# A change to a kernel

A Trainium2 kernel in raw Bass. Each change is traced through the code before it is run; then its result is given, and at the end why.

## The inputs

From the reference program:

~~~python
D_MODEL = 1024
BATCH = 1
SEQ = 256
DEPTH = 2
DEC_BATCH = 8
DEC_SEQ = 4
PAST_LEN = 1024
PAGE_SIZE = 128
HEAD_DIM = 64
ROT_DIM = HEAD_DIM // 4
ROPE_THETA = 500000.0
NORM_EPS = 1e-6
SCALE = HEAD_DIM ** -0.5
NEG_INF = -1e30
TINY = 1e-30
FORCE = 1e9
DIL_PATTERNS = ((128, 1), (512, 4), (2048, 16))
N_DIL = len(DIL_PATTERNS)
A_HEADS = 8
A_KV = 2
A_REP = A_HEADS // A_KV
A_WIDTH = A_HEADS * HEAD_DIM
A_QBLOCK = 128
B_WIDTH = D_MODEL // 2
CONV_W = 3
C_HEADS = 8
C_KV = 2
C_REP = C_HEADS // C_KV
C_WIDTH = C_HEADS * HEAD_DIM
CMP_LEN = 32
CMP_STRIDE = 16
CMP_HIDDEN = 2 * HEAD_DIM
SLC_BLOCK = 64
SLC_TOP = 16
WIN_C = 512
BAND = 128
C_QBLOCK = 64
N_NSA_ROWS = 4
N_BRANCH = 3
IN_NAMES = tuple(n for n, _ in IN_SPLITS)
IN_OFFSETS = tuple(int(v) for v in np.cumsum([w for _, w in IN_SPLITS])[:-1])
N_IN = sum(w for _, w in IN_SPLITS)
kernel_name = 'hybrid_dilated_conv_nsa_decoder_step'
~~~

The reference program's inputs, by name, type and shape:

~~~text
x_prompt: float32 [1, 256, 1024]
x_sample: float32 [8, 4, 1024]
cache_dil1_kv: float32 [2, 8, 128, 2, 2, 64]
cache_dil4_kv: float32 [2, 8, 512, 2, 2, 64]
cache_dil16_kv: float32 [2, 8, 1024, 2, 2, 64]
cache_win_kv: float32 [2, 8, 512, 2, 2, 64]
state_conv: float32 [2, 8, 2, 512]
cache_nsa_kv: float32 [2, 80, 128, 4, 2, 64]
page_table: int32 [8, 8]
norm_g: float32 [2, 1024]
w_in: float32 [2, 1024, 9752]
conv_w: float32 [2, 3, 512]
cmp_pe_k: float32 [2, 32, 64]
cmp_pe_v: float32 [2, 32, 64]
cmp_wk1: float32 [2, 2048, 128]
cmp_wk2: float32 [2, 128, 64]
cmp_wv1: float32 [2, 2048, 128]
cmp_wv2: float32 [2, 128, 64]
w_up_a: float32 [2, 512, 1024]
w_up_b: float32 [2, 512, 1024]
w_up_c: float32 [2, 512, 1024]
w_out: float32 [2, 1024, 1024]
final_norm_g: float32 [1024]
~~~

## The kernel

This version passes the check below. Parts that the changes do not touch are left out, as marked.

~~~python
import concourse.bass as bass
from concourse import mybir
import collections
import itertools
import numpy as np
FP32 = mybir.dt.float32
BF16 = mybir.dt.bfloat16
I32 = mybir.dt.int32
R32 = mybir.dt.float32r
ALU = mybir.AluOpType
ACT = mybir.ActivationFunctionType
AX = mybir.AxisListType
P = 128
D_MODEL = 1024
KT = D_MODEL // P
DEPTH = 2
SEQ = 256
REQ = 8
NEW = 4
NS = REQ * NEW
T = SEQ + NS
# ... lines 22 to 25 left out
PAST = 1024
PAGE = 128
PAGES = PAST // PAGE
HD = 64
HALF_ROT = 8
THETA = 500000.0
KV = 2
REP = 4
# ... lines 34 to 39 left out
CMP_LEN, CMP_STRIDE, SLC = 32, 16, 64
# ... lines 41 to 43 left out
NCS = (PAST - CMP_LEN) // CMP_STRIDE + 1
NBLK = PAST // SLC
# ... lines 46 to 48 left out
HB = 2
RB = REQ // HB
PARTS = (P, P, NS)
TOK0 = (0, P, 2 * P)
G_TOK = 7
KEYED = ("d1", "d4", "d16", "win", "slc")
# ... lines 55 to 57 left out
A_TYPES = ("d1", "d4", "d16")
STEP = 4
CLASS = SEQ // STEP
A_KEYS = SEQ + 2 * CLASS
FILLS_BANK = (("A", 0, REP - 1), ("A", 1, REP - 1), ("C", 1, REP - 1))
TILES = [("k", t) for t in KEYED] + [("cmp", 0), ("cmp", 1)] + [("q", t, r) for t in range(4) for r in range(REP)] + \
        [("v", t) for t in KEYED]
V_SLC = TILES.index(("v", "slc"))
V_FIRST, K_SLC = TILES.index(("v", "d1")), TILES.index(("k", "slc"))
# ... lines 67 to 79 left out
    at, out = 0, {}
# ... lines 81 to 85 left out
    layer = 0
def of_layer(key, layer):
    return (Now.layer if layer is None else layer, key)
class Signal:
    def __init__(self, nc, name, keys, by=1):
        self.sem, self.by, self.name = nc.alloc_semaphore(name), by, name
# ... lines 92 to 94 left out
    def inc(self, key, layer=None):
        self.raised += 1
        assert self.place[of_layer(key, layer)] == self.raised, (self.name, key)
        return self.sem, self.by
    def at(self, key, layer=None):
        return self.sem, self.by * self.place[of_layer(key, layer)]
class Ring:
# ... lines 102 to 108 left out
        self.slot, self.nth, self.fills, self.last = {}, {}, {}, {}
# ... lines 110 to 118 left out
    def buf(self, key, layer=None):
        return self.slot[of_layer(key, layer)]
    def fill(self, key, layer=None):
        return self.full[self.buf(key, layer)], self.by
    def is_full(self, key, layer=None):
        return self.full[self.buf(key, layer)], self.by * self.fills[of_layer(key, layer)]
    def release(self, key):
        k = of_layer(key, None)
        assert k not in self.released, k
        self.released.add(k)
        return self.free[self.slot[k]], 1
    def is_free(self, key):
        return self.free[self.buf(key)], self.nth[of_layer(key, None)] - 1
    def is_used(self, key, layer=None):
# ... lines 133 to 135 left out
def wait(eng, sem_value):
    if sem_value[1] > 0:
        eng.wait_ge(*sem_value)
def by_class(z):
    lead = " ".join("pqr"[0:len(z.shape) - 1])
    return z.rearrange(f"{lead} (m c) -> {lead} c m", c=STEP)
# ... lines 142 to 181 left out
        for kind, z in (("nround", i - 1), ("nlow", i - 2), ("norm", i)):
# ... lines 183 to 276 left out
    for layer in range(DEPTH):
# ... lines 278 to 285 left out
def trunk_program(nc, a, o):
# ... lines 287 to 296 left out
    def sb(name, shape, dt=FP32):
        place[name] = row_end[0]
        n = int(np.prod(shape[1:])) * (2 if dt == BF16 else 4)
        row_end[0] += -(-n // 32) * 32
        return nc.alloc_sbuf_tensor_at(name, shape, dt, offset=SBUF_BASE + place[name])
# ... lines 302 to 304 left out
    gT = sb("gT", [P, DEPTH + 1, KT])
    ones = sb("ones", [P, P])
    ident = sb("ident", [P, P])
    identb = sb("identb", [P, P], BF16)
    masks = sb("masks", [P, NMASK], BF16)
    rot_c = sb("rot_c", [P, T])
    rot_s = sb("rot_s", [P, T])
# ... lines 312 to 318 stand in the diff
    row_kv = sb("row_kv", [P, KV])
    n_pads = sb("n_pads", [P, 2])
    row_some = sb("row_some", [P, 1])
    number = sb("number", [P, NBLK])
    page_no = sb("page_no", [1, REQ * PAGES], I32)
    xnT = sb("xnT", [P, KT, T])
    sb("xnT_high", [P, KT, T])
    xnT_high, xnT_low = rounded("xnT_high", [P, KT, T]), rounded("xnT", [P, KT, T])
# ... lines 327 to 331 left out
    v_new, v_stack = kvp[0:NS, 3968:3968 + VW], kvp[0:3 * NS, 3968:3968 + P]
# ... lines 333 to 338 left out
    g_rows = old[:, 2180:2180 + P]
    g_hid, g_hidp, g_hidt = [old[:, 2820 + 64 * i:2820 + 64 * i + 2 * KV * NCP] for i in range(3)]
    w_gc = sb("w_gc", [P, KT, 32])
    gct = sb("gct", [P, 3, 24])
# ... lines 343 to 348 stand in the diff
    qTC = sb("qTC", [P, REP, SEQ])
    kT = sb("kT", [P, NK, SEQ])
    ktf = kT[:, :, :].rearrange("p t n -> p (t n)")
    kcr, kct = ktf[:, 0:256], ktf[:, 256:512]
    kTn = sb("kTn", [P, NK, NS])
# ... lines 354 to 357 left out
    qblk = sb("qblk", [P, 4, HB, P])
# ... lines 359 to 394 left out
    page_high = [qTC_high[:, :], rounded("tanh", [P, 4 * T], "_pages")[:, 0:1024]]
    raw_k = [oT[1][:, 0:4, :], prod[:, :].unsqueeze(1)]
    w2 = sb("w2", [P, 2, HD])
# ... lines 398 to 404 stand in the diff
    rn, eps = col(0, 3), col(3)
    rn_class, rn_tile = col(44, STEP), col(48, 2)
    mx = [col(8 + 4 * s, 4) for s in range(2)]
# ... lines 408 to 413 left out
    sg_all = col(124, 2 * 3).rearrange("p (h b) -> p h b", h=HB)
    sg = [sg_all[:, h, :] for h in range(HB)]
    scoef = col(132, 8)
    impt, impv = col(140, 17), col(157, 16)
    least, which, hitv, dropv = col(173), col(174), col(176, 16), col(192, 16)
    sgt = sb("sgt", [P, HB, 3, HEADS])
    ps = [nc.alloc_psum_tensor(f"bank{i}", [P, 512], FP32) for i in range(8)]
# ... lines 421 to 423 left out
    for layer, s in ALL:
# ... lines 425 to 445 left out
    PJ = Ring(nc, "proj_bank", pj_keys, 2)
    TR = Ring(nc, "turn_bank", tr_keys, 2)
# ... lines 448 to 450 left out
    pj = lambda k: ps[PJ.buf(k)]
    tr = lambda k: ps[2 + TR.buf(k)]
# ... lines 453 to 460 left out
    for hb in range(HB):
# ... lines 462 to 509 left out
    both = lambda *key: [key + (h,) for h in range(2)]
# ... lines 511 to 523 left out
        hb, kind, bp, lh = piece
# ... lines 525 to 527 left out
    def piece_rows(z, piece):
        _, _, bp, lh = piece
        rows = z[:, 2048 * bp:2048 * (bp + 1)].rearrange("p (m n) -> p m n", m=16)
# ... lines 531 to 535 left out
    sig = lambda name, keys, by=1: Signal(nc, name, layered(keys), by)
    layer_in = sig("layer_in", ["all"], 16 * 5)
    w1_in = sig("w1_in", ["all"], 16)
# ... lines 539 to 543 left out
    normed = sig("normed", of("norm"))
    norm_rounded = sig("norm_rounded", of("nround"))
    xn_split = sig("xn_split", range(KT))
    high_done = Signal(nc, "weights_rounded", all_of("round"))
    split_done = Signal(nc, "weights_split", all_of("split"))
    o_split = sig("outputs_split", list(range(3)))
# ... lines 550 to 555 stand in the diff
    expd = sig("probs_ready", UNITS)
    weighed = sig("weights_ready", [u for u in UNITS if u[0] == "C"])
    a_scaled = sig("mixer_a_probs_scaled", [u for u in UNITS if u[0] == "A"])
    c_scaled = sig("mixer_c_probs_scaled", [u for u in UNITS if u[0] == "C"])
    cmp_scaled = sig("cmp_probs_scaled", [0, 1])
    HIDDEN = [s[0:4] for s in of("ghidt", "hid") if s[0] == "ghidt" or s[4] == 1]
    PIECES = [s[1:] for s in of("hid")]
    half_done = sig("half_of_hidden_done", [z for z in PIECES if z[3] == 0])
    pages_rounded, pages_split = sig("pages_rounded", PIECES), sig("pages_split", PIECES)
    w1_rounded, w1_split = (sig(n, [s[1:] for s in of("wround")]) for n in ("w1_rounded", "w1_split"))
    hid_tanh = sig("hidden_tanh", HIDDEN)
    hid_done = sig("hidden_ready", HIDDEN)
    zeroed = sig("blocks_zeroed", ["all"])
    kc_done = sig("kc_roped", ["p", 0, 1])
    cexpd = sig("cmp_probs_ready", [0, 1])
    smaxed = sig("row_max_ready", [s[1:] for s in of("sexp")])
# ... lines 572 to 590 left out
    set_up, y_ready, y_out = [nc.alloc_semaphore(n) for n in ("set_up", "y_ready", "y_out")]
# ... lines 592 to 597 left out
        before = tanhs[i - 4]
# ... lines 599 to 608 left out
        before = PTR.before(key)
        return pt_used(*before) if before else (None, 0)
    def big_used(layer, key):
        kind = key[0]
# ... lines 613 to 624 left out
        kind, which, hb, h = key
# ... lines 626 to 654 left out
        kind, which, hb, h = key
# ... lines 656 to 667 left out
    with nc.Block() as block:
        @block.sync
        def _(sp):
# ... lines 671 to 693 left out
            for layer in LAYERS:
# ... lines 695 to 703 left out
                for key in loads:
# ... lines 705 to 751 left out
                    if kind == "tok":
                        while layer_loads:
                            sp.dma_start(*layer_loads.pop(0)).then_inc(layer_in.sem, 16)
                    if key == ("feat", 5):
                        sp.wait_ge(*SC.is_full(("score", ("A", 1, REP - 1), KV - 1)))
                        sp.dma_start(long[:, :], a["w1"][layer]).then_inc(*w1_in.inc("all"))
# ... lines 758 to 769 left out
        def _(pool):
# ... lines 771 to 778 left out
            for layer, s in ALL:
# ... lines 780 to 788 left out
                elif k == "pairs":
                    pool.wait_ge(*PJ.is_used(("proj", TILES.index(("cmp", 1)))))
# ... lines 791 to 806 left out
                elif k == "pages":
                    if s[1] == 1:
                        pool.wait_ge(*u_state.at("all"))
# ... lines 810 to 816 left out
        def _(pe):
            mm = nc.tensor.matmul
            def precise(out, lhs, rhs, n, weights, quarter, ready=None):
                pe.wait_ge(*split_done.at(("split", weights, quarter)))
                for c in range(n):
# ... lines 822 to 824 left out
                    for i, (l, r) in enumerate(((lh, rh), (lh, rl), (ll, rh))):
                        last = mm(out, l, r, start=(c == 0 and i == 0), stop=(c == n - 1 and i == 2))
# ... lines 827 to 830 left out
            def transposes(key, parts):
                wait(pe, TR.is_free(key))
                for i, (out, in_) in enumerate(parts):
                    n = in_.shape[0]
                    last = nc.tensor.transpose(out, in_, ident[0:n, 0:n])
                last.then_inc(*TR.fill(key))
            for layer, s in ALL:
# ... lines 838 to 844 stand in the diff
                        mm(tr(s)[:, 0:T], ones[:, :], total[:, 0:T], start=True, stop=True).then_inc(*TR.fill(s))
                        continue
                    pe.wait_ge(*summed.at(("square", KT - 2)))
                    for n, part in enumerate((total, squared_x[(KT - 1) % 2])):
                        if n:
                            pe.wait_ge(*squared.at(("square", KT - 1)))
                        for tt in range(3):
                            last = mm(tr(s)[:, tt:tt + 1], part[:, P * tt:P * (tt + 1)], ones[:, 0:1],
                                      start=(n == 0 and tt == 0), stop=(n == 1), skip_group_check=True)
                    last.then_inc(*TR.fill(s))
                elif k == "rnt":
                    pe.wait_ge(*inverted.at(("root",)))
                    pe.wait_ge(const_in, 16 * len(CONSTS))
                    ordered = by_class(rnB[0:1, 0:SEQ])
                    wait(pe, TR.is_free(s))
                    for c in range(STEP):
# ... lines 861 to 865 left out
                elif k == "spread":
                    pe.wait_ge(*inverted.at(("root",)))
                    wait(pe, TR.is_free(s))
# ... lines 869 to 872 left out
                elif k == "proj":
                    g, q4 = divmod(s[1], 4)
                    wait(pe, PJ.is_free(s))
                    wh, wl = parts_of(("tok", g), q4)
                    if (layer, s[1]) == (0, 0):
                        for h in range(2):
                            tiles = range(4 * h, 4 * h + 4)
                            pe.wait_ge(*(high_done.at(("round", ("tok", 0), 0)) if h else (first_rounded, 1)))
                            for c in tiles:
                                pe.wait_ge(*x_split.at(("start", c)))
                                for z in (xg_high, xg_low):
                                    mm(pj(s)[:, 0:T], wh[:, c, :], z[:, c, :], start=(c == 0 and z is xg_high), stop=False)
                            pe.wait_ge(*(split_done.at(("split", ("tok", 0), 0)) if h else (first_split, 1)))
                            for c in tiles:
                                last = mm(pj(s)[:, 0:T], wl[:, c, :], xg_high[:, c, :], start=False, stop=(c == KT - 1))
                        last.then_inc(*PJ.fill(s))
                        continue
                    precise(pj(s)[:, 0:T], lambda c: (wh[:, c, :], wl[:, c, :]),
                            lambda c: (xg_high[:, c, :], xg_low[:, c, :]), KT, ("tok", g), q4,
# ... lines 892 to 904 stand in the diff
                    if layer == 0:
                        pe.wait_ge(late_in, 16 * len(LATE))
                    wait(pe, TR.is_free(s))
                    for tt in range(3):
                        last = mm(tr(s)[0:PARTS[tt], 32 * tt:32 * tt + 24], gcT[:, TOK0[tt]:TOK0[tt] + PARTS[tt]],
                                  group_sum[:, :], start=True, stop=True, skip_group_check=True)
                    last.then_inc(*TR.fill(s))
                elif k == "vturn":
                    j = s[1]
                    for i in [V_SLC] if j == 0 else range(V_FIRST + 2, V_FIRST + 4):
                        pe.wait_ge(*PJ.is_used(("proj", i)))
                    if j == 0:
# ... lines 917 to 938 stand in the diff
                            lambda c: (xnT_high[:, c, :], xnT_low[:, c, :]), KT, item, q4).then_inc(*PJ.fill(s))
                elif k == "score":
                    u = s[1]
# ... lines 942 to 945 left out
                    for g in range(KV):
                        wait(pe, SC.is_free(s + (g,)))
                    head_rows = [slice(HD * g, HD * (g + 1)) for g in range(KV)]
                    if br == "A":
                        for t in range(3):
                            for h in range(2):
                                mine = slice(P * qt + CLASS * h, P * qt + CLASS * (h + 1))
                                cols = slice(SEQ + CLASS * (t - 1), SEQ + CLASS * t) if t else slice(0, SEQ)
                                for g, rows in enumerate(head_rows):
# ... lines 955 to 974 left out
                elif k == "pv":
# ... lines 976 to 980 left out
                    if r == 0:
                        wait(pe, O.is_free(okey))
# ... lines 983 to 997 left out
                elif k == "ghid":
                    pe.wait_ge(*w1_in.at("all"))
                    pe.wait_ge(*paired.at("all"))
                    wait(pe, PJ.is_free(s))
# ... lines 1002 to 1011 left out
                elif k == "gkc":
                    pe.wait_ge(*hid_done.at(("ghidt",)))
                    wait(pe, PJ.is_free(s))
# ... lines 1015 to 1021 left out
                elif k == "gates":
                    pe.wait_ge(*TR.is_used(("gct",)))
                    wait(pe, PJ.is_free(s))
                    for hb in range(HB):
                        last = mm(pj(s)[:, 32 * hb:32 * hb + 24], pick[:, hb, :], gct[0:NS, 2, :], start=True, stop=True,
                                  skip_group_check=True)
                    last.then_inc(*PJ.fill(s))
                elif k == "cscore":
                    qt = s[1]
                    wait(pe, SC.is_free(s))
                    pe.wait_ge(*kc_done.at("p"))
                    m0, m1 = MASK["cmp%d" % qt]
                    mm(sc(s)[:, 0:256], identb[:, :], masks[:, m0:m1], start=True, stop=False,
                       skip_group_check=True)
                    both = sc(s)[:, 0:256].rearrange("p (g r n) -> p r g n", g=KV, r=REP)
# ... lines 1037 to 1056 left out
                elif k == "hid":
                    _, hb, kind, bp, lh = s
                    key = s[0:4]
                    if lh == 0:
                        wait(pe, PJ.is_free(key))
# ... lines 1062 to 1075 left out
                elif k == "kc":
                    pe.wait_ge(*hid_done.at(("hid", s[1], 0, 1)))
                    wait(pe, TR.is_free(s))
# ... lines 1079 to 1082 left out
                elif k == "vc":
                    pe.wait_ge(*hid_done.at(("hid", s[1], 1, 1)))
                    wait(pe, PJ.is_free(s))
# ... lines 1086 to 1091 left out
                elif k == "sscore":
                    _, hb, what = s
                    wait(pe, SC.is_free(s))
# ... lines 1095 to 1120 left out
                    elif what == "cmp":
                        pe.wait_ge(*kc_done.at(hb))
                        for b in range(RB):
                            last = add(bank[32 * b:32 * (b + 1), 0:NCS], q(3, b), kcT[hb][:, b, 0:NCS])
                    else:
# ... lines 1126 to 1129 left out
                        for b in range(RB):
                            last = mm(bank[32 * b:32 * (b + 1), :].rearrange("p (g n) -> p g n", g=4),
                                      q(3, b), pgb(("slc", 0, hb))[:, b, 4 * z:4 * z + 4, :], start=True, stop=True)
                    last.then_inc(*SC.fill(s))
                elif k == "cmpt":
                    hb = s[1]
                    pe.wait_ge(*cnormed.at(hb))
                    transposes(s, [(tr(s)[0:NCS, 0:P], srow[:, S_CMP:S_CMP + NCS])])
                elif k == "imp":
# ... lines 1139 to 1145 stand in the diff
                    pe.wait_ge(*PJ.is_used(("imp", hb)))
                    wait(pe, ring_for(s).is_free(s))
                    mm(bank_for(s)[:, 0:NBLK + 1], same_q[:, :], impt, start=True, stop=True).then_inc(*ring_for(s).fill(s))
                elif k == "sturn":
# ... lines 1150 to 1154 left out
                    for c0, n in parts:
                        outs.append((tr(s)[0:n, at:at + P], srow[:, c0:c0 + n]))
                        at += P
                    transposes(s, outs)
                elif k == "spv":
                    _, hb, what = s
                    okey, pkey = ("o", "s", hb), ("sturn", hb, what)
                    if what == "d4":
                        wait(pe, O.is_free(okey))
                    pe.wait_ge(*pt_full(pkey))
                    pt, out = ptb(pkey), ob(okey)
                    if what in ("d4", "mix"):
# ... lines 1167 to 1169 left out
                        for c in range(n):
                            for b in range(RB):
                                last = mm(out[32 * b:32 * (b + 1), 0:P], pt[:, P * c + 32 * b:P * c + 32 * (b + 1)],
                                          vals[:, b, c0 + c, :], start=(what == "d4" and c == 0), stop=False,
                                          skip_group_check=True)
                    elif what == "anew":
                        pe.wait_ge(*v_stacked.at("all"))
# ... lines 1177 to 1208 left out
                elif k == "gate":
                    _, fh, i, q4 = s
                    wait(pe, PJ.is_free(s))
# ... lines 1212 to 1215 left out
                elif k == "up":
                    _, fh, i, q4 = s
                    pe.wait_ge(*o_split.at(i))
                    wait(pe, PJ.is_free(s))
                    wh, wl = parts_of(("up", fh, i), q4)
                    precise(pj(s)[:, 0:T], lambda c: (wh[:, c, :], wl[:, c, :]),
                            lambda c: (oT_high[i][:, c, :], oT_low[i][:, c, :]), WT, ("up", fh, i), q4)\
                        .then_inc(*PJ.fill(s))
                elif k == "down":
                    _, nh, q4 = s
                    wait(pe, PJ.is_free(s))
                    wh, wl = parts_of(("down", nh), q4)
                    precise(pj(s)[:, 0:T], lambda c: (wh[:, c, :], wl[:, c, :]),
                            lambda c: (m_high[c], m_low[c]), KT, ("down", nh), q4,
                            lambda c: merged.at((c // 4, 2, c % 4))).then_inc(*PJ.fill(s))
        @block.scalar
# ... lines 1232 to 1238 stand in the diff
                if k == "start":
                    i = s[1]
                    if i == 0:
# ... lines 1242 to 1248 left out
                    f(xg_high[:, i, :] if layer < DEPTH else xg[:, i, :], x[:, i, :], ACT.Identity,
                      scale=gT[:, layer, i:i + 1]).then_inc(*x_rounded.inc(s))
# ... lines 1251 to 1257 left out
                elif k == "root":
                    act.wait_ge(*TR.is_full(s))
                    dst, src = (rnB, tr(s)[:, 0:T]) if layer < DEPTH else (rn, tr(s)[:, 0:3])
                    f(dst, src, ACT.Sqrt, bias=eps, scale=1.0 / D_MODEL).then_inc(*TR.release(s))
                elif k == "rnt":
                    act.wait_ge(*TR.is_full(s))
                    f(rn[:, 0:2], tr(s)[:, 0:2], ACT.Copy)
                    f(rn_class, tr(s)[:, 3:3 + STEP], ACT.Copy)
                    for h in range(2):
                        rows = slice(CLASS * h, CLASS * (h + 1))
                        f(rn_tile[rows, :], tr(s)[rows, 3 + h:3 + STEP:2], ACT.Copy)
                    f(rn[0:NS, 2:3], tr(s)[0:NS, 2:3], ACT.Copy).then_inc(*TR.release(s))
                elif k == "nround":
                    act.wait_ge(*normed.at(("norm", s[1])))
                    f(xnT_high[:, s[1], :], xnT[:, s[1], :], ACT.Copy).then_inc(*norm_rounded.inc(s))
                elif k == "proj" and TILES[s[1]][0] != "cmp":
                    i = s[1]
                    act.wait_ge(*PJ.is_full(s))
                    kind = TILES[i][0]
                    if TILES[i] in RAW_AFTER:
# ... lines 1278 to 1283 stand in the diff
                    j = s[1]
                    if j == 0:
                        slc = slice(VCOL["slc"], VCOL["slc"] + P)
                        for tt, n in enumerate(PARTS):
                            last = f(v_prompt[:, tt, slc] if tt < 2 else v_new[:, slc], tr(s)[0:n, P * tt:P * (tt + 1)],
                                     ACT.Identity, scale=rn[0:n, tt:tt + 1])
                        last.then_inc(*TR.release(s))
                    else:
                        if j < 3:
                            factors = [rn_tile[:, j - 1:j], rn_class[:, 2 * j - 2:2 * j - 1], rn_class[:, 2 * j - 1:2 * j],
                                       rn[:, j - 1:j]]
                            for i, factor in enumerate(factors):
                                last = f(v_prompt[:, j - 1, P * i:P * (i + 1)], tr(s)[:, P * i:P * (i + 1)], ACT.Identity,
                                         scale=factor)
                        else:
                            last = f(v_new[:, 0:512], tr(s)[0:NS, :], ACT.Identity, scale=rn[0:NS, 2:3])
                        last.then_inc(*TR.release(s))
                elif k == "vstack":
# ... lines 1302 to 1304 left out
                    last.then_inc(*v_stacked.inc("all"))
                elif k == "round":
# ... lines 1307 to 1326 left out
                    rest = slice(512, 1024) if (layer, item, q) == (0, ("tok", 0), 0) else slice(0, None)
                    f(high_part(item, q)[:, rest], split_part(bigb(item), item, q)[:, rest], ACT.Copy)\
                        .then_inc(*high_done.inc(s))
                elif k == "firsthalf":
                    item = ("tok", 0)
                    act.wait_ge(first_of_all_in, 16)
                    f(high_part(item, 0)[:, 0:512], split_part(bigb(item), item, 0)[:, 0:512], ACT.Copy)\
                        .then_inc(first_rounded, 1)
                elif k == "gc":
                    act.wait_ge(*PJ.is_full(s))
# ... lines 1337 to 1345 stand in the diff
                        act.wait_ge(*PJ.is_full(s))
                        if kt:
                            act.wait_ge(*PJ.is_used(("feat", "c", kt - 1)))
                        f(hsb[:, :], pj(s)[:, 0:T], ACT.Copy).then_inc(*PJ.release(s))
                    elif kind[0] == "z":
# ... lines 1351 to 1353 left out
                        f(tanh[:, tanh_slot[s], :], pj(s)[:, 0:T], ACT.Tanh, scale=0.5)\
# ... lines 1355 to 1370 left out
                elif k == "pturn":
# ... lines 1372 to 1374 left out
                    for j in turns_in(s[1]):
# ... lines 1376 to 1378 left out
                        f(PTp[:, 512 * j:512 * j + cols], tr(key)[:, 0:cols], ACT.Copy).then_inc(*TR.release(key))
                elif k == "ghid":
                    act.wait_ge(*PJ.is_full(s))
                    f(g_rows, pj(s)[:, 0:P], ACT.Copy).then_inc(*PJ.release(s))
                elif k == "ghidt":
                    act.wait_ge(*TR.is_used(s))
                    f(g_hidt, g_hidp, ACT.Tanh, scale=0.5).then_inc(*hid_tanh.inc(s))
                elif k == "wround":
# ... lines 1387 to 1397 left out
                    f(W1_HIGH[kind][part], long[:, at:at + 1024], ACT.Copy).then_inc(*w1_rounded.inc(s[1:]))
# ... lines 1399 to 1412 left out
                elif k == "htail":
                    key = ("hid",) + s[1:]
                    act.wait_ge(*PJ.is_used(key))
                    f(hidt, hidp, ACT.Tanh, scale=0.5).then_inc(*hid_tanh.inc(key))
                elif k in ("gkc", "kc"):
# ... lines 1418 to 1420 left out
                    if k == "gkc":
                        act.wait_ge(*zeroed.at("all"))
# ... lines 1423 to 1426 left out
                    last.then_inc(*ring_for(s).release(s))
                elif k == "vc":
                    act.wait_ge(*PJ.is_full(s))
                    f(vcs[s[1]], pj(s)[0:64, :], ACT.Copy, scale=0.5).then_inc(*PJ.release(s))
# ... lines 1431 to 1434 left out
                elif k == "cturn":
                    act.wait_ge(*TR.is_full(s))
                    f(cpt(s[1]), tr(s)[:, 0:256], ACT.Copy).then_inc(*TR.release(s))
                elif k == "sturn":
# ... lines 1439 to 1441 left out
                    wait(act, pt_free(s))
                    parts = SROWS[s[2]][1]
                    n, cols = parts[0][1], P * len(parts)
                    f(ptb(s)[0:n, 0:cols], tr(s)[0:n, 0:cols], ACT.Copy).then_inc(*TR.release(s))
                elif k == "osplit":
# ... lines 1447 to 1452 left out
                    f(oT_high[i], oT[i][:, :, :], ACT.Copy).then_inc(*o_rounded.inc(i))
# ... lines 1454 to 1459 left out
                elif k == "cmpt":
                    act.wait_ge(*TR.is_full(s))
                    f(PTc[s[1]][0:NCS, :], tr(s)[0:NCS, 0:P], ACT.Copy).then_inc(*TR.release(s))
                elif k == "gate":
                    act.wait_ge(*PJ.is_full(s))
                    act.wait_ge(*tanh_free(s))
                    f(tanh[:, tanh_slot[s], :], pj(s)[:, 0:T], ACT.Tanh, scale=0.5).then_inc(*PJ.release(s))
        @block.vector
        def _(dve):
            v = nc.vector
            v.memset(eps, EPS).then_inc(set_up, 1)
# ... lines 1471 to 1477 stand in the diff
                ins.then_inc(dchain, 1)
                dve.wait_ge(dchain, n_link[0])
            def split(high, low, full):
# ... lines 1481 to 1483 left out
            def turn_pairs(part, turned):
                n = part.shape[1]
                cos, sin = (rot_n[:, z, :].unsqueeze(1).to_broadcast([P, n, T]) for z in range(2))
# ... lines 1487 to 1495 left out
            for layer, s in ALL:
# ... lines 1497 to 1518 left out
                elif k == "root":
# ... lines 1520 to 1524 left out
                    v.reciprocal(rn, rn).then_inc(*inverted.inc(s))
# ... lines 1526 to 1530 left out
                elif k == "proj" and TILES[s[1]][0] == "cmp":
                    dve.wait_ge(*PJ.is_full(s))
                    v.tensor_tensor(raw_cmp[:, TILES[s[1]][1], :], pj(s)[:, 0:T], rnB, ALU.mult).then_inc(*PJ.release(s))
# ... lines 1534 to 1537 left out
                elif k == "nlow":
                    i = s[1]
                    dve.wait_ge(*norm_rounded.at(("nround", i)))
                    v.tensor_tensor(xnT_low[:, i, :], xnT[:, i, :], xnT_high[:, i, :].bitcast(FP32), ALU.subtract)\
                        .then_inc(*xn_split.inc(i))
# ... lines 1543 to 1568 left out
                elif k == "rope":
# ... lines 1570 to 1576 left out
                    source = raw_q[t][:, part, :] if kind == "q" else raw_k[t][:, part, :]
# ... lines 1578 to 1589 left out
                    else:
                        if t < 3:
                            v.tensor_tensor(qTA[:, t, part, :].rearrange("p q (c m) -> p q c m", c=STEP),
                                            by_class(plain[:, :, 0:SEQ]), by_class(turned[:, :, 0:SEQ]), ALU.add)
                        else:
                            v.tensor_tensor(qTC[:, part, :], plain[:, :, 0:SEQ], turned[:, :, 0:SEQ], ALU.add)
                        for kv in range(KV):
                            rows = slice(HD * kv, HD * (kv + 1))
                            new, new_turned = (z[rows, :, SEQ:T].rearrange("p r (b t) -> p b r t", b=REQ)
                                               for z in (plain, turned))
                            out = qblk[rows, t, :, :].rearrange("p h (b k r t) -> p (h b) k r t", b=RB, k=KV, r=REP)
                            last = v.tensor_tensor(out[:, :, kv, part, :], new, new_turned, ALU.add)
                    last.then_inc(*roped.inc(s[1:]))
                elif k == "pairs":
# ... lines 1604 to 1609 stand in the diff
                            pairs = raw_cmp[HD * kv:HD * (kv + 1), :, 0:SEQ].rearrange("p k (n z) -> p k n z", z=2)
                            last = v.tensor_copy(cT[HD * par:HD * (par + 1), :, kv, 0:P], pairs[:, :, :, par])
                    last.then_inc(*paired.inc("all"))
                elif k == "feat":
                    kind, kt = s[1:]
                    if kind == "h":
                        if kt == 0:
                            dve.wait_ge(*layer_in.at("all"))
# ... lines 1618 to 1620 left out
                        continue
                    dve.wait_ge(*PJ.is_full(s))
                    un = uext[:, SEQ + 2:].rearrange("p (b t) -> p b t", t=6)
                    if kind == "c":
                        dve.wait_ge(*PJ.is_used(("feat", "h", kt)))
                        v.tensor_tensor(uext[:, 2:SEQ + 2], pj(s)[:, 0:SEQ], hsb[:, 0:SEQ], ALU.mult)
                        v.tensor_tensor(un[:, :, 2:6], pj(s)[:, SEQ:T].rearrange("p (b t) -> p b t", t=NEW),
                                        hsb[:, SEQ:T].rearrange("p (b t) -> p b t", t=NEW), ALU.mult)\
                            .then_inc(*PJ.release(s))
# ... lines 1630 to 1638 left out
                        if kt == WT - 1:
                            last.then_inc(*u_state.inc("all"))
                    elif kind == "b":
                        v.tensor_tensor(prod[:, 0:SEQ], pj(s)[:, 0:SEQ], ysb[:, 0:SEQ], ALU.mult)
                        v.tensor_tensor(prod[:, SEQ:T].rearrange("p (b t) -> p b t", t=NEW),
                                        pj(s)[:, SEQ:T].rearrange("p (b t) -> p b t", t=NEW),
                                        conv_window(ysb)[:, :, 0:NEW], ALU.mult).then_inc(*PJ.release(s))
                    elif kind == "zb":
# ... lines 1647 to 1649 left out
                        v.scalar_tensor_tensor(part, tn, 1.0, pj(s)[:, 0:T], ALU.add, ALU.mult).then_inc(*PJ.release(s))
# ... lines 1651 to 1653 left out
                    else:
                        dve.wait_ge(*tanh_done.at(s))
                        tn = tanh[:, tanh_slot[s], :]
                        v.scalar_tensor_tensor(oT[0 if kind == "za" else 2][:, kt, :], tn, 1.0, pj(s)[:, 0:T],
                                               ALU.add, ALU.mult).then_inc(*PJ.release(s))
                elif k == "score":
# ... lines 1660 to 1669 left out
                    for g in range(KV):
                        key = s + (g,)
                        dve.wait_ge(*SC.is_full(key))
                        if br == "A":
                            masked_max(prob[:, slot, g, 0:A_KEYS], sc(key)[:, 0:A_KEYS], a_mask[:, qt:qt + 1, :], A_KEYS,
                                       mx[slot][:, g:g + 1]).then_inc(*SC.release(key))
                        else:
# ... lines 1677 to 1679 left out
                            last.then_inc(*SC.release(key))
# ... lines 1681 to 1688 left out
                elif k == "scale":
# ... lines 1690 to 1699 left out
                    else:
# ... lines 1701 to 1703 left out
                        both = rec[slot].rearrange("p (z g) -> p z g", z=2)
                        gates = gct[:, qt, 8:24].rearrange("p (z g r) -> p z g r", z=2, g=KV)[:, :, :, r]
                        v.tensor_tensor(both, both, gates, ALU.mult).then_inc(*weighed.inc(u))
                elif k in ("gateA", "gateC"):
# ... lines 1708 to 1717 left out
                    v.tensor_tensor(part, out, part, ALU.mult).then_inc(*O.release(okey))
                elif k == "ghidt":
                    dve.wait_ge(stored, 16 * PROMPT_STORES * (layer + 1))
                    v.memset(vcz, 0.0).then_inc(*zeroed.inc("all"))
                    dve.wait_ge(*TR.is_full(s))
                    rows = by_kind(tr(s)[:, 0:P])
                    link(v.tensor_copy(pe_b[:, :], rows[:, :, 0, POS_ROW]))
                    v.tensor_tensor(by_kind(g_hidp), rows[:, :, :, 0:NCP],
                                    pe_b[:, :].unsqueeze(2).unsqueeze(3).to_broadcast([P, 2, KV, NCP]), ALU.add)\
                        .then_inc(*TR.release(s))
# ... lines 1728 to 1741 left out
                elif k == "hpost":
# ... lines 1743 to 1754 left out
                    last.then_inc(*PJ.release(key))
# ... lines 1756 to 1764 left out
                elif k in ("gkcr", "kc"):
# ... lines 1766 to 1776 left out
                    if k == "gkcr":
                        for g in range(KV):
                            rows = slice(HD * g, HD * (g + 1))
# ... lines 1780 to 1783 left out
                elif k == "gates":
# ... lines 1785 to 1789 left out
                    last.then_inc(*PJ.release(s))
# ... lines 1791 to 1793 left out
                elif k == "cscore":
# ... lines 1795 to 1801 left out
                    v.tensor_tensor(pv, sv, cmx.unsqueeze(2).to_broadcast([P, HEADS, 32]), ALU.subtract)\
                        .then_inc(*SC.release(s))
# ... lines 1804 to 1822 left out
                elif k == "imp":
                    hb = s[1]
                    dve.wait_ge(*PJ.is_full(s))
                    v.tensor_copy(impt, pj(s)[:, 0:NBLK + 1]).then_inc(*PJ.release(s))
                elif k == "impsum":
                    hb = s[1]
                    dve.wait_ge(*ring_for(s).is_full(s))
                    v.tensor_copy(impv, bank_for(s)[:, 0:NBLK]).then_inc(*ring_for(s).release(s))
# ... lines 1831 to 1836 left out
                elif k == "sscore" and s[2][0:3] != "slc":
# ... lines 1838 to 1842 left out
                    last.then_inc(*SC.release(s))
                elif k == "sscore":
                    z = int(s[2][-1])
                    dve.wait_ge(*SC.is_full(s))
                    masked_max(srow[:, S_SLC + 512 * z:S_SLC + 512 * (z + 1)], sc(s)[:, :],
                               dropv[:, 8 * z:8 * (z + 1)].unsqueeze(2).to_broadcast([P, 8, SLC]), SLC, TOPS["slc"][:, z:z + 1])\
                        .then_inc(*SC.release(s))
                elif k in ("soA", "soC"):
# ... lines 1851 to 1879 left out
                    else:
                        last.then_inc(*O.release(okey))
                        dve.wait_ge(*O.is_used(okey))
                    v.tensor_copy(o_sb[:, HD:2 * HD], acc).then_inc(*so_done.inc(s))
                elif k in ("sgateA", "sgateC"):
# ... lines 1885 to 1887 left out
                    for par in range(2):
                        rows = slice(HD * par, HD * (par + 1))
# ... lines 1890 to 1893 left out
                    last.then_inc(*TR.release(s))
                elif k == "up":
# ... lines 1896 to 1902 left out
                    v.scalar_tensor_tensor(dst, tn, 1.0, pj(s)[:, 0:T], ALU.add, ALU.mult)\
                        .then_inc(*PJ.release(s))
# ... lines 1905 to 1912 left out
                elif k == "down":
# ... lines 1914 to 1918 left out
                    v.scalar_tensor_tensor(part, pj(s)[:, 0:T], 0.25, part, ALU.mult, ALU.add).then_inc(*PJ.release(s))
def constants():
    f = np.float32
    c = {}
    c["ident"] = np.eye(P, dtype=f)
    inv = (np.float32(THETA) ** (-(2.0 / 16) * np.arange(HALF_ROT, dtype=f))).astype(f)
# ... lines 1925 to 1928 left out
    rc, rs = rot(np.concatenate([np.arange(SEQ), PAST + np.arange(NS) % NEW]))
    c["rot_c"], c["rot_s"] = np.ones((P, T), f), np.zeros((P, T), f)
    for g in range(KV):
        c["rot_c"][HD * g:HD * g + 16], c["rot_s"][HD * g:HD * g + 16] = rc.T, rs.T
    bc, bs = rot(CMP_STRIDE * np.arange(64) + CMP_LEN - 1.0)
    c["blk_c"], c["blk_s"] = np.ones((P, 64), f), np.zeros((P, 64), f)
# ... lines 1935 to 1941 stand in the diff
    row = np.arange(P)
    rb, rg, rr, rt = row // 32, row // 16 % 2, row // 4 % 4, row % 4
    key = rb * 1000 + rg * 100 + rt
    c["same_q"] = (key[:, None] == key[None, :]).astype(f)
    pick = np.zeros((NS, HB, P), f)
    for hb in range(HB):
        pick[NEW * (RB * hb + rb) + rt, hb, row] = 1
    c["pick"] = pick
    c["row_head"] = (REP * rg + rr == np.arange(HEADS)[:, None]).T.astype(f)
    c["row_kv"] = (rg == np.arange(KV)[:, None]).T.astype(f)
    c["row_some"] = (row >= CMP_LEN - 1).astype(f)[:, None]
    c["n_pads"] = (WIN - row[:, None] - P * np.arange(2)).astype(f)
    c["number"] = np.broadcast_to(np.arange(NBLK, dtype=f), (P, NBLK))
    m = {}
    q, k = row[:, None] + P, np.arange(SEQ)[None, :]
# ... lines 1957 to 1973 left out
    for hb in range(HB):
        mine = jn // NEW == RB * hb + rb[:, None]
# ... lines 1976 to 1979 left out
    at, total = mask_at()
# ... lines 1981 to 2000 left out
    at, cols = 0, {}
# ... lines 2002 to 2019 left out
    A["w_gc"] = tiles(np.pad(cols["g_c"], ((0, 0), (0, 0), (0, 8))), 32)[:, 0].reshape(D, P, KT, 32)
# ... lines 2021 to 2062 left out
def kernel(**inputs):
# ... lines 2064 to 2089 left out
    def rows(*zs):
# ... lines 2091 to 2103 left out
~~~

## The check

Each version is built for the chip and then run in the instruction-level simulator with its race detector on. The run must end, and the outputs must be finite and agree with the reference within bounds. A version can fail by a data race, a semaphore race, a deadlock, NaN or inf, wrong values, a read of memory that it has not written, or a refusal by the build. The simulator fills memory that was never written with NaN and refuses most reads of bytes that still belong to an earlier tile.

## Change 1, to the kernel above

~~~diff
--- before.py
+++ after.py
@@ -312,7 +312,7 @@
     blk_c = sb("blk_c", [P, 64])
     blk_s = sb("blk_s", [P, 64])
     group_sum = sb("group_sum", [P, 24])
-    overlap = sb("overlap", [64, NBLK + 1])
+    overlap = sb("overlap", [P, NBLK + 1])
     same_q = sb("same_q", [P, P])
     pick = sb("pick", [NS, HB, P])
     row_head = sb("row_head", [P, HEADS])
@@ -343,6 +343,11 @@
     oT = [sb(f"oT_{m}", [P, WT, T]) for m in "abc"]
     raw_q = [oT[0], oT[2], oT[1], oT[0]]
     raw_v = oT[2]
+    v_near, v_win = raw_v[:, 0, :], raw_v[:, 3, :]
+    v_far = raw_v[:, 1:3, :].rearrange("p t n -> p (t n)")
+    far_blocks = v_far[:, 0:2 * SEQ].rearrange("p (c t m) -> p t c m", c=STEP, t=2)
+    def new_tokens(i):
+        return v_far[:, 2 * SEQ + NS * (i - 1):2 * SEQ + NS * i] if i in (1, 2) else raw_v[:, i, SEQ:T]
     qTA = long[:, 0:3 * REP * SEQ].rearrange("p (t r n) -> p t r n", t=3, r=REP)
     w1 = long[:, :].rearrange("p (k l n) -> p k l n", k=2, l=16)
     mT = long[:, 0:KT * T].rearrange("p (k n) -> p k n", k=KT)
@@ -398,7 +403,7 @@
     pe_c = sb("pe_c", [P, 2, 16])
     pe_b = sb("pe_b", [P, 2])
     kcz = sb("kcz", [P, KV, 32])
-    PTc = [sb(f"PTc{hb}", [64, P]) for hb in range(HB)]
+    PTc = [sb(f"PTc{hb}", [P, P]) for hb in range(HB)]
     small = sb("small", [P, 256])
     def col(at, n=1):
         return small[:, at:at + n]
@@ -550,6 +555,7 @@
     ROPED = [s[1:] for s in of("rope")]
     roped = sig("roped", ROPED)
     paired = sig("raw_rows_paired", ["all"])
+    gc_scaled = sig("gate_weights_scaled", ["all"])
     tanh_done = sig("tanh_done", [s for s in of("feat") if s[1][0] == "z"])
     u_state = sig("conv_state_ready", ["all"])
     maxed = sig("max_ready", UNITS)
@@ -838,7 +844,7 @@
                 Now.layer = layer
                 k = s[0]
                 if k == "root":
-                    pe.wait_ge(set_up, 4)
+                    pe.wait_ge(set_up, 6)
                     wait(pe, TR.is_free(s))
                     if layer < DEPTH:
                         pe.wait_ge(*summed.at(("square", KT - 1)))
@@ -892,13 +898,11 @@
                             lambda c: x_split.at(("start", c))).then_inc(*PJ.fill(s))
                 elif k == "gc":
                     wait(pe, PJ.is_free(s))
-                    pe.wait_ge(*layer_in.at("all"))
-                    pe.wait_ge(*xn_split.at(KT - 1))
-                    for n, (c, part) in enumerate((c, part) for c in range(2) for part in (xnT_high, xnT_low)):
+                    pe.wait_ge(*gc_scaled.at("all"))
+                    for c in range(2):
                         for j in range(4):
-                            last = mm(pj(s)[32 * j:32 * (j + 1), 0:T], w_gc[:, 2 * j + c, :],
-                                      part[:, 2 * j + c, :].bitcast(FP32), start=(n == 0), stop=(n == 3),
-                                      skip_group_check=True)
+                            last = mm(pj(s)[32 * j:32 * (j + 1), 0:T], w_gc[:, 2 * j + c, :], x[:, 2 * j + c, :],
+                                      start=(c == 0), stop=(c == 1), skip_group_check=True)
                     last.then_inc(*PJ.fill(s))
                 elif k == "gct":
                     pe.wait_ge(*PJ.is_used(("gc",)))
@@ -917,22 +921,19 @@
                         transposes(s, [(tr(s)[0:PARTS[tt], P * tt:P * (tt + 1)],
                                         prod[:, TOK0[tt]:TOK0[tt] + PARTS[tt]]) for tt in range(3)])
                     else:
-                        n = PARTS[j - 1]
-                        natural = [(tr(s)[0:n, P * i:P * (i + 1)], raw_v[:, i, TOK0[j - 1]:TOK0[j - 1] + n])
-                                   for i in range(3 if j < 3 else 0, 4)]
                         if j < 3:
-                            wait(pe, TR.is_free(s))
-                            c, ordered = 2 * (j - 1), by_class(raw_v[:, 0:3, 0:SEQ])
-                            for i in range(3):
-                                for h in range(2):
-                                    source = ordered[:, 0, c + h, :] if i == 0 else ordered[:, 1 + h, c + i - 1, :]
-                                    mm(tr(s)[CLASS * h:CLASS * (h + 1), P * i:P * (i + 1)], source, ident[:, :],
-                                       start=True, stop=True, skip_group_check=True)
-                        transposes(s, natural)
+                            mine, c = slice(P * (j - 1), P * j), 2 * (j - 1)
+                            sources = [v_near[:, mine], v_far[:, P * c:P * (c + 1)], v_far[:, P * (c + 1):P * (c + 2)],
+                                       v_win[:, mine]]
+                        else:
+                            sources = [new_tokens(i) for i in range(4)]
+                        transposes(s, [(tr(s)[0:PARTS[j - 1], P * i:P * (i + 1)], z) for i, z in enumerate(sources)])
                 elif k == "feat":
                     i = FEATS.index(s[1:])
                     item = ("feat", i // 4)
                     wait(pe, PJ.is_free(s))
+                    if i == 0:
+                        pe.wait_ge(*xn_split.at(KT - 1))
                     q4 = i % 4
                     wh, wl = parts_of(item, q4)
                     precise(pj(s)[:, 0:T], lambda c: (wh[:, c, :], wl[:, c, :]),
@@ -1139,7 +1140,7 @@
                     hb = s[1]
                     pe.wait_ge(*TR.is_used(("cmpt", hb)))
                     wait(pe, PJ.is_free(s))
-                    mm(pj(s)[:, 0:NBLK + 1], PTc[hb][0:NCS, :], overlap[0:NCS, :], start=True, stop=True)\
+                    mm(pj(s)[:, 0:NBLK + 1], PTc[hb][:, :], overlap[:, :], start=True, stop=True)\
                         .then_inc(*PJ.fill(s))
                 elif k == "impsum":
                     hb = s[1]
@@ -1232,7 +1233,7 @@
         def _(act):
             f = nc.scalar.activation
             act.dma_start(gT[:, :, :], a["norm_g"]).then_inc(g_in, 16)
-            act.wait_ge(set_up, 4)
+            act.wait_ge(set_up, 6)
             for layer, s in ALL:
                 Now.layer = layer
                 k = s[0]
@@ -1278,6 +1279,12 @@
                         act.wait_ge(*roped.at(RAW_AFTER[TILES[i]]))
                     dst = raw_q[TILES[i][1]][:, TILES[i][2], :] if kind == "q" else raw_k[i // K_SLC][:, i % K_SLC, :] \
                         if kind == "k" else prod[:, :] if i == V_SLC else raw_v[:, i - V_FIRST, :]
+                    if kind == "v" and TILES[i][1] in A_TYPES:
+                        t = i - V_FIRST
+                        classes = far_blocks[:, t - 1, :, :] if t else v_near[:, 0:SEQ].rearrange("p (c m) -> p c m", c=STEP)
+                        f(classes, by_class(pj(s)[:, 0:SEQ]), ACT.Copy)
+                        f(new_tokens(t), pj(s)[:, SEQ:T], ACT.Copy).then_inc(*PJ.release(s))
+                        continue
                     f(dst, pj(s)[:, 0:T], ACT.Copy, scale=SCALE if kind == "q" else 1.0).then_inc(*PJ.release(s))
                 elif k == "vturn":
                     act.wait_ge(*TR.is_full(s))
@@ -1337,9 +1344,9 @@
                     f(gcT, pj(s)[:, 0:T], ACT.Copy).then_inc(*PJ.release(s))
                 elif k == "gct":
                     act.wait_ge(*TR.is_full(s))
-                    both = tr(s)[:, 0:64].rearrange("p (t n) -> p t n", t=2)
-                    f(gct[:, 0:2, :], both[:, :, 0:24], ACT.Tanh, scale=0.5)
-                    f(gct[0:NS, 2, :], tr(s)[0:NS, 64:88], ACT.Tanh, scale=0.5).then_inc(*TR.release(s))
+                    for tt, n in enumerate(PARTS):
+                        last = f(gct[0:n, tt, :], tr(s)[0:n, 32 * tt:32 * tt + 24], ACT.Tanh, scale=rn[0:n, tt:tt + 1])
+                    last.then_inc(*TR.release(s))
                 elif k == "feat":
                     kind, kt = s[1:]
                     if kind == "h":
@@ -1471,7 +1478,9 @@
             v.memset(ones[:, :], 1.0).then_inc(set_up, 1)
             v.memset(qblk[:, :, :, :], 0.0).then_inc(set_up, 1)
             v.memset(kcz[:, :, :], 0.0).then_inc(set_up, 1)
-            dve.wait_ge(set_up, 4)
+            for rows in PTc:
+                v.memset(rows[:, :], 0.0).then_inc(set_up, 1)
+            dve.wait_ge(set_up, 6)
             n_link = [0]
             def link(ins):
                 n_link[0] += 1
@@ -1604,6 +1613,9 @@
                     for kind in range(2):
                         dve.wait_ge(*PJ.is_used(("proj", TILES.index(("cmp", kind)))))
                     dve.wait_ge(*layer_in.at("all"))
+                    v.scalar_tensor_tensor(w_gc[:, :, :], w_gc[:, :, :], 0.5,
+                                           gT[:, layer, :].unsqueeze(2).to_broadcast([P, KT, 32]), ALU.mult, ALU.mult)\
+                        .then_inc(*gc_scaled.inc("all"))
                     for kv in range(KV):
                         last = v.tensor_copy(cT[:, :, kv, P:P + 16], pe_c[:, :, :])
                         for par in range(2):
@@ -1935,7 +1947,7 @@
     for g in range(KV):
         c["blk_c"][HD * g:HD * g + 16], c["blk_s"][HD * g:HD * g + 16] = bc.T, bs.T
     c["group_sum"] = (np.arange(P)[:, None] % 32 == np.arange(24)[None, :]).astype(f)
-    cs, ss = CMP_STRIDE * np.arange(64)[:, None], SLC * np.arange(NBLK + 1)[None, :]
+    cs, ss = CMP_STRIDE * np.arange(P)[:, None], SLC * np.arange(NBLK + 1)[None, :]
     ov = np.clip(np.minimum(cs + CMP_LEN, ss + SLC) - np.maximum(cs, ss), 0, None) / CMP_STRIDE
     ov[NCS:] = 0
     c["overlap"] = ov.astype(f)
~~~

### Trace

1. Hunks in order.
 - `overlap` becomes [128, 17].
 - Views `v_near`, `v_win`, `v_far`, `far_blocks` and `new_tokens` are laid over `raw_v` (`oT[2]`).
 - `PTc` becomes [128, 128].
 - A signal `gc_scaled` is added.
 - PE waits for `set_up` 6.
 - PE `gc` reads `x` and waits on `gc_scaled`; its waits on `layer_in` and `xn_split` go.
 - PE `vturn` uses transposes only.
 - PE `feat` 0 waits on `xn_split`.
 - `imp` contracts over 128 rows.
 - ACT waits for `set_up` 6.
 - ACT writes V of the three A types by class.
 - ACT `gct` scales by `rn`.
 - DVE zeroes both `PTc` buffers.
 - DVE `pairs` scales `w_gc` in place.
 - The `overlap` constant gets 128 rows.

2. Space. `sb` sizes by `shape[1:]`: `overlap` keeps 17*4 bytes and each `PTc` keeps 512. Nothing moves. The constant is built with `np.arange(P)` and `ov[NCS:] = 0`, NCS = (1024-32)//16+1 = 63, so its shape is [128, 17] and rows 63 to 127 are zero, matching the tile.

3. `PTc`. Could PE read NaN in rows 63 to 127? DVE memsets all 128 rows of both buffers. The increments are eps, ones, qblk, kcz and two for `PTc`: 6. PE and ACT both wait for 6, so rows 63 to 127 are zero before `imp`, and ACT's `PTc[s[1]][0:NCS, :]` write follows the memset. Nothing printed writes the upper rows later. 0*0 adds nothing, so the sum is the old one. Another engine's wait on `set_up` in omitted lines cannot be read.

4. V layout. `raw_v[:, 1:3, :]` has T = 288 per row, so `v_far` is 576 columns. `v_far[:, 0:512]` splits as c=4, t=2, m=64: the element for (c, t, m) is at 128c+64t+m. `new_tokens(1)` is 512:544 and `new_tokens(2)` is 544:576; no overlap. `new_tokens(0)` and `(3)` are 256:288 of their own rows.

5. ACT writes. Tile t=0 writes `v_near[:, 0:SEQ]` as [128, 4, 64], from `by_class(pj)`, whose 2-D case is "p (m c) -> p c m", also [128, 4, 64]. Tiles 1 and 2 write `far_blocks[:, 0]` and `[:, 1]`. Tile 3 (`win`) is not in `A_TYPES` and takes the old copy; `slc` goes to `prod`. Both new instructions are fp32 PSUM to SBUF, legal on ScalarE. The release rides on the second; the Trainium skill's PSUM page says the ScalarE queue is strict FIFO, and the second also reads the bank last.

6. PE reads, j=1: c=0. Old block 0 took classes 0 and 1 of d1, 64 rows each; new `v_near[:, 0:128]` is those classes. Old block 1 took `ordered[:, 1 + h, 0]`, class 0 of d4 then d16; new `v_far[:, 0:128]` is t=0 then t=1 of class 0. Block 2 is class 1, 128:256. j=2: c=2, near 128:256, far 256:384 and 384:512. Both match `rn_tile` and `rn_class` in the unchanged ACT code. j=3: four [128, 32] sources give tr[0:32, 128i:128i+128]. Outputs reach column 512, one bank. `transposes` takes the free wait once. Identity rows are `in_.shape[0]` = 128.

7. Are all V writes finished before j=1? PE waits on `is_used` of V_FIRST+2 and V_FIRST+3; tiles 0 and 1 were written earlier on the same ACT queue. The waits cover it.

8. Does the wider footprint of tile d4 hit old data? Its blocks reach into row 2 of `oT[2]`, which held raw q of type 1, part 2, until its rope. Formerly that row was touched only by d16. The protecting line is `act.wait_ge(*roped.at(RAW_AFTER[TILES[i]]))`, ahead of the new branch. The contents of `RAW_AFTER` are left out. If its first V entry names the last rope of q1, everything is covered; if it is split by half, d4 could precede the wait. This stays an unresolved risk, with no printed line showing a fault.

9. `gc` algebra. Old: tanh(0.5 * sum w*x*g*rn). New: `w_gc` becomes w*0.5*g, the matmul sums with `x`, and `gct` multiplies by `rn` per token. `gT[:, layer, :]` is [128, 8], broadcast to [128, 8, 32] as `w_gc`. Rows after the gct transposition are tokens, and `rn[0:n, tt]` is the natural-order factor written in `rnt`. Token tile 2 has n=32 and `rn[0:NS, 2:3]` is written. Values agree.

10. `gc` PSUM. For c=0, four `start` matmuls go to quadrants 0 to 3; for c=1 they accumulate. The PSUM page gives a zero region as bank times the written quadrants, so j=1 does not clear j=0. Chunks 2j+c cover 0 to 7. Both operands are fp32.

11. Who orders the reads? `w_gc`: DVE waits `layer_in`, scales, and raises `gc_scaled`; PE waits on it, so the dropped `layer_in` wait is implied for other PE uses too. `gT`: ACT reads it in `start`, raises `x_rounded`, and the split chain that PE awaits through `x_split` follows; DVE's exact wait is in omitted lines. `x`: PE has passed `x_split.at(("start", c))` for all c in the projections, so `x` has arrived or been updated by `down`. `down` writes `x` later, after PJ fills issued by PE behind `gc`.

12. `xn_split` was formerly awaited at `gc`. The printed readers of `xnT_high` and `xnT_low` in matmuls are the `feat` ones; `feat` 0 now waits before `precise`. Later features follow it if the first scheduled is index 0, as the name order suggests.

13. Deadlock? PE `gc` needs DVE `pairs`, which needs the two cmp projections and `layer_in`. If the schedule put `gc` ahead of the cmp projections, PE would block itself. The schedule lines are left out; nothing printed places it there. Signal `gc_scaled` is raised once per layer, as `sig` counts.

14. `rn` on ACT. It is written in `rnt`, then read as a pointer scale in `gct`. Between them ACT copies `gcT`, and PE waits on that release before filling TR for `gct`; ACT then waits for `TR.is_full`. Provided `rnt` stands earlier in the schedule, that round trip orders the read. Its placement is unseen, though `vturn` needs `rn` too.

15. Weighing. Index maps, counts, shapes and algebra all close. The riskiest new access is the d4 write into row 2 of `oT[2]`, guarded by the `RAW_AFTER` wait; next come the unseen places of `pairs` and `rnt` ahead of `gc` and `gct`. No printed line fails, so the forecast is a pass, with a data race as the main alternative.

Verdict before the run: it passes the check (chance of passing: 79 in 100).

### Result

The version passed the check. It also gave the right result on a Trainium2 chip.

## Why change 1 passed

A near version failed with a data race:

~~~text
RaceCondition: Single-core race (core 0)
READ(xnT_r_72) without proper synchronization with prior op WRITE(xnT_r_72) which is DVE instruction #145, but this READ is only synchronized with DVE instructions through #143.
Prior Instruction I-14557 : DVE TensorTensor wait:S[norm_rounded]>=8 out=[dt.float32r@xnT_r_72_set+2016:[[2304, 128], [1, 288]]] in=[dt.float32@xnT_69_set+2016:[[2304, 128], [1, 288]], dt.float32@xnT_high_r_71_set+2016:[[2304, 128], [1, 288]]] op=AluOpType.subtract  update:S[xn_split]++1
[cut]
~~~

From that version to this one:

~~~diff
--- before.py
+++ after.py
@@ -933,4 +933,6 @@
                     item = ("feat", i // 4)
                     wait(pe, PJ.is_free(s))
+                    if i == 0:
+                        pe.wait_ge(*xn_split.at(KT - 1))
                     q4 = i % 4
                     wh, wl = parts_of(item, q4)
~~~

The change takes the `xn_split` wait out of `gc`, which now reads `x`, although `feat` still reads `xnT_high` and `xnT_low`. The easiest break was therefore `feat` 0 reading the last split chunk too early.

`pe.wait_ge(*xn_split.at(KT - 1))` under `if i == 0` prevents this. DVE raises `xn_split` once per chunk, so chunk 7 is the eighth raise of the layer, and its `nlow` first waits for ACT's rounding. The low and high parts are thus both ready.

The near version lacks only those two lines. Its message names a write to `xnT_r_72` at offset 2016, which is 7*288 (chunk 7). That write waits on `norm_rounded` >= 8, is DVE #145 and raises `xn_split`. The reader was ordered only through #143. The message does not print the reader; it is likely a `feat` 0 matmul in `precise`. The new `gc_scaled` wait and the weight waits did not cover that write.

The old kernel was protected because `gc` waited on `xn_split` on the same PE queue. The rule comes from the code and the message: of DVE's own work, another DVE signal orders only what comes up to its own increment. The simulator passed this version, and the chip gave the right result.

The trace in hindsight. The forecast was right. Step 12 decided it: it finds that the printed matmul readers of the split parts are the `feat` ones and that `feat` 0 now waits before `precise`. Step 15 left this out and ranked the d4 write first.

Steps 8, 12, 13 and 14 name their dependence on `RAW_AFTER` or the schedule. Steps 7, 10 and 11 also lean on unseen lines without saying so: the projection order, the declaration of `x`, and where `down` writes. The simulator pass settles for the checker that the `RAW_AFTER` wait, the place of `pairs` before `gc`, and `rnt` before `gct` suffice in this schedule.

To carry over. When a matmul is switched to another source and its waits go with it, list the later readers on that queue that relied on those waits, and check that the first of them now waits for the last chunk's own signal or for another signal that covers that write.
